# A change to a kernel

A Trainium2 kernel in raw Bass. Each change is traced through the code before it is run; then its result is given, and at the end why.

## The inputs

From the reference program:

~~~python
D_MODEL = 2048
BATCH = 1
SEQ = 256
DEPTH = 1
HEAD_DIM = 64
HEADS_PER_MIXER = 8
N_MIXERS = 4
MIX_WIDTH = N_MIXERS * HEADS_PER_MIXER * HEAD_DIM
D_FF = 4 * D_MODEL
QBLK = 128
EPS = 1e-6
NEG = -1e30
BIG = 1e30
N_BUCKETS = 32
MAX_EXACT = 16
MAX_DISTANCE = 4096
N_BIAS_HEADS = 3 * HEADS_PER_MIXER
NSA_KV_GROUPS = 2
NSA_Q_PER_GROUP = HEADS_PER_MIXER // NSA_KV_GROUPS
NSA_KV_WIDTH = NSA_KV_GROUPS * HEAD_DIM
NSA_CMP_LEN = 32
NSA_CMP_STRIDE = 16
NSA_CMP_HIDDEN = 256
NSA_SEL_LEN = 64
NSA_TOP_N = 16
NSA_WINDOW = 512
MOBA_BLOCK = 256
MOBA_TOPK = 3
LONGNET_PATTERNS = ((128, 1), (512, 4), (2048, 16))
GW = HEADS_PER_MIXER * HEAD_DIM
PROJ_SIZES = (
    GW, NSA_KV_WIDTH, NSA_KV_WIDTH, NSA_KV_WIDTH, NSA_KV_WIDTH, NSA_KV_WIDTH, NSA_KV_WIDTH, 3 * HEADS_PER_MIXER,
    GW, GW, GW,
    GW, GW, GW, HEADS_PER_MIXER,
    GW, GW, GW,
)
PROJ_WIDTH = 5920
DEPTH_2 = 2
CHUNK = 64
NEG_2 = -1e30
CONV_K = 4
HD_A = 128
W_A = D_MODEL // 2
H_A = W_A // HD_A
H_B = 4
def setup_inputs(seed=0):
    out = dict(first_inputs(seed))
    for name, value in second_inputs(seed + 1).items():
        if name != "x":
            out[name + "_2"] = value
    return out
def setup_inputs(seed=0):
    import zlib
    import numpy as np
    out = dict(_drawn_inputs(seed))
    spreads = {}
    factors = {'ev_qn_gain_2': 8.0,
     'ev_kn_gain_2': 8.0,
     'ev_rel_bias_2': 8.0,
     'od_conv_c_b_2': 6.641,
     'od_gate_b_2': 3.353,
     'od_onorm_2': 6.022}
    for name, (base, spread) in spreads.items():
        noise = np.random.default_rng([zlib.crc32(name.encode()), seed]).standard_normal(out[name].shape)
        drawn = base * np.exp(spread * noise) if base else spread * noise
        out[name] = jnp.asarray(drawn.astype(out[name].dtype))
    for name, factor in factors.items():
        out[name] = (out[name] * factor).astype(out[name].dtype)
    return out
~~~

## The kernel

This version passes the check below. Parts that the changes do not touch are left out, as marked.

~~~python
from contextlib import ExitStack
import math
import numpy as np
import concourse.bass as bass
from concourse import mybir
F32 = mybir.dt.float32
F32R = mybir.dt.float32r
BF16 = mybir.dt.bfloat16
ALU = mybir.AluOpType
ACT = mybir.ActivationFunctionType
AX = mybir.AxisListType.X
P = 128
T = 256
TT = T // P
D = 2048
DC = D // P
EPS = 1e-6
NEG = -1e30
HD = 64
HEADS = 8
GRAN = 2
# ... lines 22 to 25 left out
N_CMP = 15
# ... lines 27 to 49 left out
    rows = np.arange(T).reshape(TT, P).T
# ... lines 51 to 70 left out
    col, batches, rows = {}, [[]], 0
# ... lines 72 to 79 left out
VEC_COL, VEC_BATCHES = vector_columns()
# ... lines 81 to 90 left out
class Engine:
    def __init__(self, name, engine, sem, chained):
        self.name, self.e, self.sem, self.chained = name, engine, sem, chained
        self.count, self.met = 0, {}
        self.other = 0
    def wait(self, *tickets):
        for t in tickets:
            if t is None:
                continue
            if isinstance(t, list):
                self.wait(*t)
                continue
            sem, value = t
            assert value > 0
            if self.met.get(id(sem), 0) < value:
                self.met[id(sem)] = value
                self.e.wait_ge(sem, value)
    def op(self, make, after=(), signal=True, stream=False, alone=False):
        self.wait(*after)
        if self.chained and self.count and not (stream or alone):
            self.wait((self.sem, self.count))
        if not signal:
            make(self.e)
            return None
        self.count += 1
        if not stream:
            self.other = self.count
        make(self.e).then_inc(self.sem, 1)
        return (self.sem, self.count)
    def last(self):
        return (self.sem, self.count) if self.count else None
    def last_other(self):
        return (self.sem, self.other) if self.other else None
class Program:
    def __init__(self, nc, ctx, dram):
        self.nc, self.ctx, self.dram = nc, ctx, dram
        self.pe = Engine("tensor", nc.tensor, self.semaphore("pe_done"), False)
        self.dve = Engine("vector", nc.vector, self.semaphore("dve_done"), True)
        self.act = Engine("scalar", nc.scalar, self.semaphore("act_done"), True)
        self.pool = Engine("gpsimd", nc.gpsimd, self.semaphore("pool_done"), True)
        self.sp = Engine("sync", nc.sync, self.semaphore("sp_done"), False)
        self.raw = self.sbuf("w_raw", [P, RAW_SLOTS, GRAN * 512], F32)
        self.w_hi = self.sbuf("w_hi", [P, SPLIT_SLOTS, GRAN * 512], F32R)
        self.w_lo = self.sbuf("w_lo", [P, SPLIT_SLOTS, GRAN * 512], F32R)
        self.raw_sem = [self.semaphore(f"w_raw_landed{i}") for i in range(RAW_SLOTS)]
        self.raw_used = [[] for _ in range(RAW_SLOTS)]
        self.split_used = [None] * SPLIT_SLOTS
        self.tiles = []
        self.split = []
        self.products = {}
        self.n_used = 0
        self.chunk_ready = {}
        self.x_read = {}
        self.XA = (self.sbuf("xa_hi", [P, DC, T], F32R), self.sbuf("xa_lo", [P, DC, T], F32R))
        self.XB = (self.sbuf("xb_hi", [P, DC, T], F32R), self.sbuf("xb_lo", [P, DC, T], F32R))
        self.g_bank = [[self.psum(f"gemm{s}{t}") for t in range(TT)] for s in range(2)]
        self.g_read = [[None, None], [None, None]]
        self.bank = [self.psum(f"bank{i}") for i in range(4)]
        self.n_group = 0
        self.n_misc = 0
        self.stores = []
        self.later = []
    def semaphore(self, name):
        return self.ctx.enter_context(self.nc.semaphore(name))
    def sbuf(self, name, shape, dt=F32):
        return self.ctx.enter_context(self.nc.sbuf_tensor(name, shape, dt))
    def psum(self, name):
        return self.ctx.enter_context(self.nc.psum_tensor(name, [P, 512], F32))
    def dma(self, pairs, after=(), store=False):
        sem = self.semaphore(f"moved{self.n_misc}")
        self.n_misc += 1
        self.pool.wait(*after)
        for to, frm in pairs:
            self.pool.e.dma_start(to, frm).then_inc(sem, 16)
        t = (sem, 16 * len(pairs))
        if store:
            self.stores.append(t)
        return t
    def marks(self):
        return [e.last_other() for e in (self.pe, self.dve, self.act, self.pool)]
    def settle(self):
        marks = self.marks()
        yield
        yield
        for e in (self.pe, self.dve, self.act, self.pool):
            e.wait(*marks)
    def barrier(self, *more):
        marks = [*more, *[e.last_other() for e in (self.pe, self.dve, self.act, self.pool)]]
        for e in (self.pe, self.dve, self.act, self.pool):
            e.wait(*marks)
        return marks
    def plan(self, name, weight, rows, cols, groups):
        self.products[name] = (len(self.tiles), len(rows), groups)
        for c0, w in groups:
# ... lines 185 to 188 left out
    def split_tile(self):
# ... lines 190 to 192 left out
        self.sp.wait(*self.raw_used[slot])
        piece = self.raw[:, slot, 0:GRAN * w]
        self.sp.e.dma_start(piece.rearrange("p (c n) -> p c n", c=GRAN), src).then_inc(self.raw_sem[slot], 16)
        landed = (self.raw_sem[slot], 16 * (i // RAW_SLOTS + 1))
        hi, lo = self.w_hi[:, s, 0:GRAN * w], self.w_lo[:, s, 0:GRAN * w]
# ... lines 198 to 208 left out
        for g, (c0, w) in enumerate(groups):
# ... lines 210 to 246 left out
def interleave(main, side, per=1):
    due = 0.0
    for _ in main:
        due += per
        while due >= 1:
            next(side, None)
            due -= 1
    for _ in side:
        pass
def fill(main, side):
    for n in main:
        for _ in range(n or 0):
            next(side, None)
    for _ in side:
        pass
def run(gen):
    for _ in gen:
# ... lines 264 to 266 left out
def pipeline(items, stages, stride=2, until=None):
    state = [dict() for _ in items]
    for slot in range(stride * (len(items) - 1) + len(stages)):
        if until is not None and slot % stride == 0 and slot // stride < len(items):
            while not until(items[slot // stride]):
                yield
        for s in reversed(range(len(stages))):
            i = (slot - s) // stride
            if 0 <= i < len(items) and stride * i + s == slot:
# ... lines 276 to 284 stand in the diff
        self.stat = self.sbuf("stat", [P, 256])
        self.spare = self.sbuf("spare", [P, T])
        self.arena = self.sbuf("arena", [P, ARENA])
        self.bank_read = [None] * 4
        self.attn_n = 0
# ... lines 290 to 295 stand in the diff
        d = self.dram
        w = d["w_in"][0]
        self.plan("in0", w, range(DC), 0, [(0, 512), (512, 512), (1024, 280)])
        self.plan("in1", w, range(DC), 1304, even_split(1536))
        self.plan("in2", w, range(DC), 2840, even_split(1544))
        self.plan("in3", w, range(DC), 4384, even_split(1536))
        self.plan("out_a", d["w_out"][0], range(12), 0, even_split(D))
        self.plan("out_b", d["w_out"][0], range(12, 16), 0, even_split(D))
# ... lines 304 to 321 left out
    def c(self, name, rows=P, lo=0, hi=None):
        at, w = CONST_COLS[name]
        return self.const[0:rows, at + lo:at + (w if hi is None else hi)]
    def view(self, at, *dims, rows=P):
        n = int(np.prod(dims))
        assert at + n <= ARENA, (at, n)
        v = self.arena[0:rows, at:at + n]
        if len(dims) == 1:
            return v
        names = "abcd"[:len(dims)]
# ... lines 332 to 363 stand in the diff
        one = self.dve.op(lambda e: e.memset(self.view(U_AT, 24, rows=64)[32:33, :], 1.0))
        got = self.dma([(ext[0:32, :], self.dram["rel_bias"]), (sel, self.dram["buckets"])], after=[one])
        for _ in range(4):
            yield
        res = self.view(U_AT + 1056, 2, BIAS_W, rows=16)
        tickets = []
        for i, (h0, n) in enumerate(((0, 16), (16, 8))):
            t = self.pe.op(lambda e, i=i, h0=h0, n=n: e.matmul(
                self.bank[i][0:n, :], ext[:, h0:h0 + n], sel[:, i * BIAS_W:(i + 1) * BIAS_W],
                start=True, stop=True), after=[got, one, self.bank_read[i]])
            tickets.append(self.dve.op(lambda e, i=i, n=n: e.tensor_copy(res[0:n, i, :], self.bank[i][0:n, :]),
                                       after=[t]))
            self.bank_read[i] = tickets[-1]
        sc = self.scratch["bias"]
        self.bias_stored = self.dma([(sc[0:16, :], res[:, 0, :]), (sc[16:24, :], res[0:8, 1, :])],
                                    after=tickets, store=True)
        self.pool.wait(self.bias_stored)
        yield
    def to_x(self, src, n_chunks, x, chunk0, gain=None, after=(), banks=(2, 3), free=None):
        x_hi, x_lo = x
        xn = "A" if x is self.XA else "B"
        for e in (self.act, self.dve):
            e.wait(self.x_read.get(xn) if free is None else free)
        for c in range(0, n_chunks, 2):
# ... lines 388 to 396 left out
            if gain is None:
                hi = x_hi[:, k:k + m, :].rearrange("p a t -> p (a t)")
                lo = x_lo[:, k:k + m, :].rearrange("p a t -> p (a t)")
                r = self.act.op(lambda e, hi=hi, bank=bank, m=m: e.activation(hi, bank[:, 0:m * T], ACT.Copy), after=[t],
                                alone=True)
# ... lines 402 to 418 left out
    def squares(self, xs, ss, g, junk, after=()):
        for tt in range(TT):
# ... lines 421 to 423 left out
    def row_rstd(self, ss, out, after=()):
        self.dve.op(lambda e: e.tensor_reduce(out, ss, AX, ALU.add), after=[*after, self.act.last_other()])
        t = self.dve.op(lambda e: e.tensor_scalar(out, out, 1.0 / D, EPS, ALU.mult, ALU.add))
        t = self.act.op(lambda e: e.activation(out, out, ACT.Sqrt), after=[t])
        return self.dve.op(lambda e: e.reciprocal(out, out), after=[t])
    def ss(self, i):
        return self.stat[:, 224 + 8 * i:232 + 8 * i].rearrange("p (t g) -> p t g", t=TT)
    def r(self, i):
        return self.stat[:, 208 + 2 * i:210 + 2 * i]
# ... lines 433 to 435 left out
        self.squares(xs, self.ss(1), g, junk, after=after)
    def lead_in(self, product, prepare, xs, gain, junk, r):
        ready = [prepare(0), prepare(1)]
        free = self.x_read.get("A", [])
        for g in range(4):
            self.feed(xs, g, gain, junk, ready[g], free)
            if g + 2 < 4:
                ready.append(prepare(g + 2))
# ... lines 444 to 446 left out
        self.r_ready = self.row_rstd(self.ss(1), r)
    def add_normed(self, y, x, grow_r):
# ... lines 449 to 456 stand in the diff
            out = []
            for tt in range(TT):
                yc = y[:, tt, c0:c0 + w]
# ... lines 460 to 468 stand in the diff
        grow = self.view(at, D)
        row = self.dram[name][0, :]
        return grow, self.dma([(grow, bass.AP(row.tensor, row.offset, [[0, P], [1, D]]))], after=after)
    def evac_copy(self, dst, r=None):
        def evacuate(g, c0, w, banks, after):
            out = []
            for tt in range(TT):
                out.append(self.act.op(lambda e: e.activation(
                    dst(tt, c0, w), banks[tt][:, 0:w], ACT.Copy, scale=1.0 if r is None else r[:, tt:tt + 1]),
# ... lines 478 to 480 left out
    def behind(self, marks, evac, here=None):
        def evacuate(g, c0, w, banks, after):
            self.act.wait(*marks)
# ... lines 484 to 493 left out
    def evac_nsa(self, buf, r):
        plain = self.evac_copy(lambda tt, c0, w: buf[:, tt, c0:c0 + w], r)
        def evacuate(g, c0, w, banks, after):
# ... lines 497 to 499 left out
            for tt in range(TT):
                dst = buf[:, tt, 0:512].rearrange("p (r g d) -> p g r d", g=2, d=HD)
                src = banks[tt][:, :].rearrange("p (g r d) -> p g r d", g=2, d=HD)
                for g2 in range(2):
                    out.append(self.act.op(lambda e, g2=g2: e.activation(dst[:, g2], src[:, g2], ACT.Copy,
                                                                     scale=r[:, tt:tt + 1]),
# ... lines 506 to 508 left out
    def transposed_pairs(self, src, n, dst, scale=None, after=(), parts=P):
# ... lines 510 to 528 left out
    def attention(self, heads, qk, bias, value, hd, finish, ready, pbuf):
# ... lines 530 to 591 left out
        def result(h, st):
            n = st["n"]
            ri = self.stat[:, 48 + 4 * (n % 4):50 + 4 * (n % 4)]
            dve.op(lambda e: e.reciprocal(ri, st["r"]), after=[st["e"]], alone=True)
            dve.wait(st["w"])
            self.bank_read[2] = finish(h, st["o"], ri)
        yield from pipeline(heads, [scores, maximum, exponent, turn, keep, weigh, result])
    def block_one(self):
        dram = self.dram
# ... lines 601 to 619 stand in the diff
                    self.act.wait(*self.mixed.get(m - 2, ()))
                    return copy(g, c0, w, banks, after)
                copy = self.evac_copy(lambda tt, c0, w: bufs[m % 2][:, tt, c0:c0 + w], self.r(0))
                yield from self.gemm(f"in{m}", self.XA, range(DC), evacuate, lambda: m == 1 or m - 2 in self.mixed)
                projected.append(m)
            yield from self.gemm("out_a", self.XB, range(12),
                                 self.evac_copy(lambda tt, c0, w: mixacc[:, tt, c0:c0 + w]))
        def mixers():
            for m, mixer in enumerate((self.nsa, self.moba, self.fox, self.dilated)):
# ... lines 629 to 644 stand in the diff
    def up(self, j):
        r = self.r(1)
        def evacuate(g, c0, w, banks, after):
# ... lines 648 to 650 left out
            out = [self.act.op(lambda e: e.activation(h[:, tt, :], banks[tt][:, :], ACT.Relu,
                                                      scale=r[:, tt:tt + 1]), alone=True,
# ... lines 653 to 665 left out
    def mlp(self, x, up):
# ... lines 667 to 676 left out
        grow, got = self.gain_row("g_mlp_post", 4096, [self.act.last(), self.dve.last(), self.pe.last()])
        junk = self.view(6144, 512)
        self.act.wait(self.pe.last_other(), self.pool.last_other())
        down(7, self.evac_normed(y, y, grow, junk, [got]))
        self.row_rstd(self.ss(0), self.r(4))
        even = self.even_first(x)
# ... lines 683 to 695 left out
        return u, self.dma([(u, src)], after=[self.bias_stored, self.pe.last()])
# ... lines 697 to 725 left out
        u, got = self.toeplitz(m)
        yield from self.plain_mixer(buf, self.bias_terms(u), [got], m)
    def dilated(self, buf, m):
        u, got = self.toeplitz(2)
        yield from self.plain_mixer(buf, self.bias_terms(u), [got], m)
    def log_sigmoid(self, x, tmp, after=()):
# ... lines 732 to 737 left out
    def fox(self, buf, m):
        fb = self.view(U_AT, 16, rows=8)
        got = self.dma([(fb[:, 0:1], self.dram["fox_bias"].rearrange("o h -> h o"))], after=[self.pe.last()])
# ... lines 741 to 745 left out
        for tt in range(TT):
# ... lines 747 to 749 left out
        self.dve.wait(got)
        r = self.dve.op(lambda e: e.tensor_scalar(f, self.bank[3][0:8, 0:T], fb[:, 0:1], None, ALU.add), after=[t])
        self.bank_read[3] = r
# ... lines 753 to 765 left out
    def sigmoid(self, out, x, after=()):
# ... lines 767 to 769 left out
        dram = self.dram
# ... lines 771 to 776 left out
        rows = lambda name: dram[name][0].rearrange("(c p) n -> p c n", p=P)
# ... lines 778 to 833 left out
        zeroed = self.pool.op(lambda e: e.memset(uc_all, 0.0), after=[self.pe.last_other()])
# ... lines 835 to 839 left out
        blk = self.view(R_AT + 4608, DC, 2, N_CMP)
        hid = self.view(R_AT + 5088, 2, 2 * N_CMP)
        tm = self.view(R_AT + 5148, 2, 2 * N_CMP)
        for which, x2 in enumerate(x2s):
# ... lines 844 to 895 left out
        for tt in range(TT):
# ... lines 897 to 917 left out
        for tt in range(TT):
# ... lines 919 to 932 left out
        for tt in range(TT):
# ... lines 934 to 947 left out
        self.bank_read[2] = self.dve.last()
        self.s_free = [self.dve.last()] * 2
        self.bank_read[3] = self.dve.last()
        yield from self.mixer_out(o_sb, m)
    def turn_in_place(self, buf, col, scales, dst_bank, after=()):
        bank = self.bank[dst_bank]
# ... lines 954 to 962 left out
        self.bank_read[dst_bank] = r
        return r
    def head_rstd(self, rows, n, tmp, out, eps_scale, after=()):
# ... lines 966 to 970 left out
    def silu_twice(self, x, tmp, after=()):
        t = self.act.op(lambda e: e.activation(tmp, x, ACT.Tanh, scale=0.5), after=[*after, self.dve.last()])
        return self.dve.op(lambda e: e.scalar_tensor_tensor(x, tmp, 1.0, x, ALU.add, ALU.mult), after=[t])
    def even_first(self, x):
        a = self.view(EV_A, TT, 4096)
        copy = self.evac_copy(lambda tt, c0, w: a[:, tt, c0:c0 + w], self.r(2))
        def evacuate(g, c0, w, banks, after):
            self.act.wait(self.x_stored, self.dve.last_other())
# ... lines 979 to 983 left out
    def even_layer(self, first):
        a = self.view(EV_A, TT, 4096)
        xs = self.scratch["x"].rearrange("(t p) d -> p t d", p=P)
        b = self.view(EV_B, TT, 3072)
        g = self.view(EV_A, TT, 2056)
        acc = self.view(EV_A + 4112, TT, D)
        r = self.r(2)
        run(first)
        def rel():
            yield from self.settle()
            yield from self.rel_attention(a)
        interleave(self.gemm("ev_b", self.XA, range(DC), self.evac_copy(lambda tt, c0, w: b[:, tt, c0:c0 + w], r)),
                   rel())
        here = []
        def rows():
            yield from self.settle()
            yield from self.mlstm_rows(b, g, self.landing(here))
        interleave(self.gemm("ev_g", self.XA, range(DC), self.behind(self.marks(), self.evac_copy(
            lambda tt, c0, w: g[:, tt, c0:c0 + w], r), here)), rows())
        def heads():
            yield from self.settle()
            yield from self.mlstm(b, g)
        interleave(self.gemm("ev_out_a", self.XB, range(8), self.behind(self.marks(), self.evac_copy(
            lambda tt, c0, w: acc[:, tt, c0:c0 + w]))), heads(), EV_PACE)
        marks = self.barrier()
        x = self.view(EV_B, TT, D)
        got = self.dma([(x, xs)], after=[*marks, self.x_stored])
        junk = self.view(EV_B + 4096, 512)
        summed = [self.pool.op(lambda e: e.tensor_tensor(x[:, :, g * 512:(g + 1) * 512], x[:, :, g * 512:(g + 1) * 512],
                                                         acc[:, :, g * 512:(g + 1) * 512], ALU.add), after=[got])
                  for g in range(4)]
        xa_free = self.x_read["A"]
        def evacuate(g, c0, w, banks, after):
            out = [self.dve.op(lambda e: e.tensor_tensor(x[:, tt, c0:c0 + w], banks[tt][:, 0:w], x[:, tt, c0:c0 + w],
                                                         ALU.add), after=[after, summed[g]]) for tt in range(TT)]
            def turn():
                self.feed(x, g, self.v("od_norm_2", 0, DC), junk, [out[-1]], xa_free)
                if g == 3:
                    self.r_ready = self.row_rstd(self.ss(1), self.r(3))
                    self.store_x(x, self.x_stored)
            self.later.append([2, turn])
            return out
        run(self.gemm("ev_out_b", self.XB, range(8, 16), evacuate))
    def rel_attention(self, a):
        tmp = self.view(U_AT2, 2048)
        st = self.stat[:, 64:96].rearrange("p (t h) -> p t h", t=TT)
        for tt in range(TT):
# ... lines 1031 to 1039 left out
        for tt in range(TT):
# ... lines 1041 to 1045 left out
        got = self.dma([(u, bass.AP(src.tensor, src.offset + 129, [[1, P], [w, HEADS], [1, T]]))],
                       after=[self.dve.last(), self.act.last()])
# ... lines 1048 to 1071 left out
    def mlstm_rows(self, b, g, landed):
        dram = self.dram
        HB, DB = 4, 256
        rows = self.view(U_AT2, 5, T, rows=4)
        full = self.view(U_AT2 + 5 * T, T)
        bias = self.stat[0:4, 200:202]
        w = dram["ev_if_bias_2"]
        got = self.dma([(bias[:, k:k + 1], w[:, HB * k:HB * (k + 1)].rearrange("o h -> h o")) for k in range(2)])
# ... lines 1080 to 1087 left out
        bank = self.bank[3]
# ... lines 1089 to 1096 left out
        self.bank_read[3] = r
# ... lines 1098 to 1107 left out
        for _ in range(6):
            yield
        for k, row in enumerate((ng, em)):
            for tt in range(TT):
                s = self.pe.op(lambda e: e.transpose(bank[:, (k * TT + tt) * 4:(k * TT + tt + 1) * 4],
                                                     row[:, tt * P:(tt + 1) * P], self.c("ident", 4, 0, 4)),
                               after=[t, self.bank_read[3]])
        cols = self.stat[:, 64:80]
        t_cols = self.dve.op(lambda e: e.tensor_copy(cols, bank[:, 0:16]), after=[s])
        self.bank_read[3] = t_cols
        yield
    def mlstm(self, b, g):
        HB, DB = 4, 256
# ... lines 1121 to 1132 stand in the diff
        pbuf, ptbuf = self.view(PBUF2, 384), self.view(PBUF2 + 384, 384)
        o_sb = self.view(PBUF2 + 768, TT, DB)
# ... lines 1135 to 1141 stand in the diff
                for j, (lh, rh) in enumerate(terms):
                    t = pe.op(lambda e: e.matmul(dbank[:, i * P:(i + 1) * P], lh, rh, start=(j == 0),
                                                 stop=(j == len(terms) - 1)))
            for i, (qb, kb) in enumerate(blocks):
                for dc in range(2):
                    c = h * DB + dc * P
# ... lines 1148 to 1150 left out
            act.wait(prev[0])
# ... lines 1152 to 1155 left out
            for k, (lo, hi) in enumerate(((0, P), (P, 3 * P))):
                t2 = dve.op(lambda e: e.tensor_tensor_reduce(
                    out=pbuf[:, lo:hi], in0=sbank[:, lo:hi], in1=pbuf[:, lo:hi], scale=1.0, scalar=0.0,
                    op0=ALU.mult, op1=ALU.add, accum_out=den[:, k:k + 1]), after=[t, s])
# ... lines 1160 to 1164 left out
            d = dve.op(lambda e: e.tensor_scalar(den, den, 0.25, None, ALU.mult))
            yield
            for i in range(3):
# ... lines 1168 to 1173 stand in the diff
            yield
            for qb, terms in ((0, ((0, 0),)), (1, ((1, 1), (2, 0)))):
                for j, (i, kb) in enumerate(terms):
                    s = pe.op(lambda e: e.matmul(o[:, qb, :], ptbuf[:, i * P:(i + 1) * P],
                                                 b[:, kb, 2048 + h * DB:2048 + (h + 1) * DB], start=(j == 0),
                                                 stop=(j == len(terms) - 1)), after=[t, self.bank_read[2]])
            prev[1] = s
# ... lines 1181 to 1192 left out
    def odd_layer(self):
# ... lines 1194 to 1197 left out
        def evacuate(g, c0, w, banks, after):
            self.act.wait(self.x_stored, self.dve.last_other(), self.pe.last_other())
            return copy(g, c0, w, banks, after)
        run(self.gemm("od_c", self.XA, range(DC), evacuate))
        self.barrier()
# ... lines 1203 to 1205 left out
        def evacuate(g, c0, w, banks, after):
            out = []
            for tt in range(TT):
                for lo, hi, dst, off in ((c0, min(c0 + w, 3072), qkv, 0), (max(c0, 3072), c0 + w, zab, 3072)):
                    if hi > lo:
                        out.append(self.act.op(lambda e: e.activation(
                            dst[:, tt, lo - off:hi - off], banks[tt][:, lo - c0:hi - c0], ACT.Copy,
                            scale=r[:, tt:tt + 1]), after=[after, self.r_ready]))
# ... lines 1214 to 1221 left out
        self.barrier()
        ys = self.scratch["y"].rearrange("(t p) d -> p t d", p=P)
        stage = [self.view(OD_T + i * 1024, TT, 512) for i in range(2)]
        got = [self.dma([(stage[i], xs[:, :, i * 512:(i + 1) * 512])]) for i in range(2)]
# ... lines 1226 to 1240 left out
        marks = [e.last_other() for e in (self.pe, self.dve, self.act)]
        for g in range(4):
            cols = slice(g * 512, (g + 1) * 512)
            y_here.append(self.dma([(y[:, :, cols], ys[:, :, cols])], after=[*marks, y_stored[g]]))
        def finish(g, c0, w, banks, after):
            r = [self.dve.op(lambda e: e.tensor_tensor(y[:, tt, c0:c0 + w], banks[tt][:, 0:w], y[:, tt, c0:c0 + w],
                                                       ALU.add), after=[after, y_here[g]]) for tt in range(TT)]
            dst = self.out[0][:, c0:c0 + w].rearrange("(t p) d -> p t d", p=P)
# ... lines 1249 to 1260 stand in the diff
        self.dve.op(lambda e: e.tensor_scalar(out, x, sign, 0.0, ALU.mult, ALU.max))
        t = self.dve.op(lambda e: e.tensor_tensor(tmp, tmp, x, ALU.min))
        t = self.act.op(lambda e: e.activation(tmp, tmp, ACT.Exp), after=[t])
        t = self.act.op(lambda e: e.activation(tmp, tmp, ACT.Ln, bias=1.0))
        return self.dve.op(lambda e: e.tensor_tensor(out, out, tmp, ALU.add), after=[t])
    def rg_lru(self, c):
        NB = 8
        dve, act, pe = self.dve, self.act, self.pe
        a_all = self.view(OD_C + 4096, NB, T)
        m_all = self.view(OD_C + 6144, NB, T)
        gw = self.view(OD_C + 8192, NB, T)
        got = self.dma([(gw, self.dram["od_gate_w_2"][0].rearrange("n c d -> c n d"))],
                       after=[self.dve.last(), self.act.last(), self.pe.last()])
        sp = self.stat[:, 100:108]
# ... lines 1275 to 1280 left out
        def turn(n, st):
# ... lines 1282 to 1284 left out
            for half, col in ((0, n * P), (1, 1024 + n * P)):
                for tt in range(TT):
                    st["t"] = pe.op(lambda e: e.transpose(
                        st["bank"][:, half * T + tt * P:half * T + (tt + 1) * P], c[:, tt, col:col + P],
# ... lines 1289 to 1300 stand in the diff
            for half in range(2):
                st["t"] = pe.op(lambda e: e.matmul(st["g"][:, half * T:(half + 1) * T], gw[:, n, half * P:(half + 1) * P],
                                                   st["x"], start=True, stop=True), after=[st["c"]])
        def squash(n, st):
            g, a, x = st["g"], a_all[:, n, :], st["x"]
            ig = c[:, :, n * P:(n + 1) * P]
            act.op(lambda e: e.activation(a, g[:, 0:T], ACT.Tanh, bias=hgb[:, n:n + 1], scale=0.5), after=[st["t"], ready])
            t = act.op(lambda e: e.activation(ig, g[:, T:2 * T].rearrange("p (t n) -> p t n", t=TT), ACT.Tanh,
                                              bias=hgb[:, 8 + n:9 + n], scale=0.5))
# ... lines 1310 to 1331 left out
        marks = self.marks()
        act.wait(self.x_read["B"], *marks)
        for n0 in range(0, NB, 2):
            blocks = slice(n0, n0 + 2)
            th = a_all[:, blocks, :].rearrange("p n (t k) -> p n t k", t=TT)
# ... lines 1337 to 1352 left out
    def square_sums(self, rows, n, junk, out, after=()):
# ... lines 1354 to 1357 left out
    def rstd(self, out, scale, after=()):
# ... lines 1359 to 1363 left out
        ident = self.c("ident")
# ... lines 1365 to 1398 left out
        got = self.dma([(alog, self.dram["od_a_log_2"].rearrange("o h -> h o")),
                        (dtb, self.dram["od_dt_bias_2"].rearrange("o h -> h o"))])
        full = self.view(OD_F, T)
        a8, t8, s8 = (self.view(OD_F + (1 + i) * T, T, rows=8) for i in range(3))
        bank = self.bank[3]
        for tt in range(TT):
            t = pe.op(lambda e: e.transpose(bank[0:8, tt * P:(tt + 1) * P], zab[:, tt, 1024:1032], ident),
                      after=[self.bank_read[3]])
        self.bank_read[3] = dve.op(lambda e: e.tensor_scalar(a8, bank[0:8, 0:T], dtb, None, ALU.add), after=[t, got])
# ... lines 1408 to 1412 left out
        for tt in range(TT):
# ... lines 1414 to 1418 left out
        for _ in range(6):
            yield
        for k, row in enumerate((full[0:8, 0:P], full[0:8, P:T], a8[:, 0:P])):
# ... lines 1422 to 1433 left out
        st = self.stat[:, 64:96].rearrange("p (t h) -> p t h", t=TT)
# ... lines 1435 to 1454 left out
        for tt in range(TT):
            self.silu_twice(zab[:, tt, 0:1024], self.view(OD_T, 1024), after=[dve.last()])
            yield
    def delta_core(self, qkv, zab):
        dve, act, pe = self.dve, self.act, self.pe
        ident = self.c("ident")
# ... lines 1461 to 1465 left out
        Q = 4
        for h0 in range(0, HEADS, Q):
            self.barrier()
# ... lines 1469 to 1478 left out
            self.barrier()
            yield 1
            A = [self.view(OD_M + tt * 2560, Q, P) for tt in range(TT)]
            X = [self.view(OD_M + tt * 2560 + 512, Q, P) for tt in range(TT)]
            Y = [self.view(OD_M + tt * 2560 + 1024, Q, P) for tt in range(TT)]
            B = [self.view(OD_M + tt * 2560 + 1536, Q, P) for tt in range(TT)]
            L = [self.view(OD_M + tt * 2560 + 2048, Q, P) for tt in range(TT)]
            S = [self.view(OD_S + tt * 512, Q, P) for tt in range(TT)]
            exps, a_ready, b_ready = [None, None], [None, None], [None, None]
            for tt in range(TT):
                tok = slice(tt * P, (tt + 1) * P)
                b0, b1 = self.bank[2 * tt], self.bank[2 * tt + 1]
# ... lines 1491 to 1500 left out
                for i, h in enumerate(heads):
                    k = tt * 8 + h
                    act.op(lambda e: e.activation(A[tt][:, i, :], b0[:, i * P:(i + 1) * P], ACT.Exp,
                                                  bias=dec[:, k:k + 1]), after=[t])
                for i, h in enumerate(heads):
                    k = tt * 8 + h
                    g = act.op(lambda e: e.activation(S[tt][:, i, :], b1[:, i * P:(i + 1) * P], ACT.Exp,
                                                      bias=ndec[:, k:k + 1]))
                exps[tt] = g
            yield 1
            for tt in range(TT):
                tok = slice(tt * P, (tt + 1) * P)
                b0, b1 = self.bank[2 * tt], self.bank[2 * tt + 1]
                for i, h in enumerate(heads):
                    ks = kT[:, i, tok]
                    pe.op(lambda e: e.matmul(b0[:, i * P:(i + 1) * P], ks, ks, start=True, stop=True), after=[exps[tt]])
# ... lines 1517 to 1529 stand in the diff
            hs = slice(2048 + h0 * P, 2048 + (h0 + Q) * P)
            kcol = slice(1024 + h0 * P, 1024 + (h0 + Q) * P)
            eye = ident.unsqueeze(1).to_broadcast([P, Q, P])
            first = self.c("level0").unsqueeze(1).to_broadcast([P, Q, P])
            l_ready = [joined(1, tt, [a_ready[tt]]) for tt in range(TT)]
            y_ready = [None, None]
            for tt in range(TT):
                b0 = self.bank[2 * tt]
                pe.wait(self.bank_read[2 * tt])
                t = dve.op(lambda e: e.tensor_tensor(B[tt], A[tt], first, ALU.mult))
                for i in range(Q):
# ... lines 1541 to 1547 stand in the diff
            def tokens(tt, sl):
                return qkv[:, tt, sl].rearrange("p (i n) -> p i n", i=Q)
            kbe, kd = kT[:, 0:2, :], kT[:, 2:4, :]
            kbe, kd = (k.rearrange("p a (b n) -> p (a b) n", n=P) for k in (kbe, kd))
            vb = A
            for lv in range(1, N_LEVELS):
# ... lines 1554 to 1558 left out
                for tt in range(TT):
                    b0 = self.bank[2 * tt]
# ... lines 1561 to 1569 left out
                for tt in range(TT):
                    b0, b1 = self.bank[2 * tt], self.bank[2 * tt + 1]
# ... lines 1572 to 1585 left out
            self.barrier()
# ... lines 1587 to 1619 left out
    def delta_out(self, qkv, zab, free):
        dve = self.dve
        st = self.stat[:, 64:80].rearrange("p (t h) -> p t h", t=TT)
        half = self.stat[:, 80:88]
        marks = self.barrier()
        for tt in range(TT):
# ... lines 1626 to 1630 left out
        for h in range(0, HEADS, 4):
            cols = slice(h * P, (h + 4) * P)
# ... lines 1633 to 1642 left out
    def finish_all(self):
        self.sp.wait(*self.stores)
        for e in (self.pe, self.dve, self.act, self.pool):
            self.sp.wait(e.last())
PROJ_A, PROJ_B = 0, 3088
OSB = 6176
# ... lines 1649 to 1651 left out
R_AT = PBUF + 1536
# ... lines 1653 to 1655 left out
PBUF2 = U_AT2 + 2048
EV_O = PBUF2 + 1536
# ... lines 1658 to 1662 left out
OD_S = OD_K + 1024
OD_M = OD_S + 1024
MIX_PACE = 1.7
# ... lines 1666 to 1678 stand in the diff
            "ev_if_bias_2", "ev_qn_gain_2", "ev_kn_gain_2", "ev_rel_bias_2", "ev_w_out_2", "od_norm_2", "od_w_in_2",
            "od_conv_c_w_2", "od_conv_c_b_2", "od_gate_w_2", "od_gate_b_2", "od_lambda_2", "od_conv_d_w_2",
            "od_a_log_2", "od_dt_bias_2", "od_onorm_2", "od_w_out_2"]
def kernel(**inputs):
    import concourse.bacc as bacc
    from concourse.bass_utils import run_bass_kernel_spmd
    nc = bacc.Bacc("TRN2", target_bir_lowering=False, num_devices=1)
    arrays, dram = {}, {}
    for name in IN_NAMES:
        a = np.ascontiguousarray(inputs[name])
        arrays[f"in_{name}"] = a
        dram[name] = nc.dram_tensor(f"in_{name}", a.shape, F32, kind="ExternalInput").ap()
    for name, a in (("consts", CONSTS), ("buckets", BUCKETS)):
        arrays[f"in_{name}"] = a
        dram[name] = nc.dram_tensor(f"in_{name}", a.shape, F32, kind="ExternalInput").ap()
    out = nc.dram_tensor("out_0", (1, T, D), F32, kind="ExternalOutput").ap()
# ... lines 1695 to 1700 stand in the diff
~~~

## The check

Each version is built for the chip and then run in the instruction-level simulator with its race detector on. The run must end, and the outputs must be finite and agree with the reference within bounds. A version can fail by a data race, a semaphore race, a deadlock, NaN or inf, wrong values, a read of memory that it has not written, or a refusal by the build. The simulator fills memory that was never written with NaN and refuses most reads of bytes that still belong to an earlier tile.

## Change 1, to the kernel above

~~~diff
--- before.py
+++ after.py
@@ -276,9 +276,9 @@
                 stages[s](items[i], state[i])
         yield
 class Kernel(Program):
-    def __init__(self, nc, ctx, dram, out, scratch):
+    def __init__(self, nc, ctx, dram, out, scratch, stop):
         super().__init__(nc, ctx, dram)
-        self.out, self.scratch = out, scratch
+        self.out, self.scratch, self.stop = out, scratch, stop
         self.const = self.sbuf("const", [P, CONSTS.shape[1]])
         self.vec = self.sbuf("vec", [P, len(VEC_BATCHES) * P])
         self.masks_bf = self.sbuf("masks_bf", [P, 3 * P], BF16)
@@ -290,6 +290,7 @@
         self.plan_all()
         self.s_free = [None, None]
         self.p_free = [None, None]
+        self.gained = [None] * 4
         self.n_hid, self.hid_read, self.down_done = 0, [None, None], {}
         self.pt_free = [None, None]
     def plan_all(self):
@@ -332,32 +333,53 @@
         return v.rearrange(f"p ({' '.join(names)}) -> p {' '.join(names)}", **{k: d for k, d in zip(names, dims)})
     def v(self, name, i=0, n=1):
         return self.vec[:, VEC_COL[name] + i:VEC_COL[name] + i + n]
-    def load_constants(self):
-        got = self.dma([(self.const[:, :], self.dram["consts"])])
-        rows = self.view(0, len(VEC_BATCHES), P)
-        zeroed = self.dve.op(lambda e: e.memset(rows, 0.0))
+    def load_first(self):
+        ident, n = self.c("ident"), DC
+        row = self.dram["g_mix_pre"].rearrange("o (a p) -> (o a) p", p=P)
+        rows = self.vector_rows()[0:n, 0, :]
+        sem = self.semaphore("first_landed")
+        self.sp.e.dma_start(ident, self.dram["consts"][:, 0:P]).then_inc(sem, 16)
+        self.sp.e.dma_start(rows, row).then_inc(sem, 16)
+        return rows, (sem, 32)
+    def first_gain(self, rows, got):
+        bank, n = self.bank[3], DC
+        t = self.pe.op(lambda e: e.transpose(bank[:, 0:n], rows, self.c("ident", n, 0, n)), after=[got])
+        return self.dve.op(lambda e: e.tensor_copy(self.vec[:, 0:n], bank[:, 0:n]), after=[t])
+    def vector_rows(self):
+        return self.view(OSB + 480, len(VEC_BATCHES), P)
+    def load_rest(self):
+        sem = self.semaphore("constants_landed")
+        self.sp.e.dma_start(self.const[:, P:], self.dram["consts"][:, P:]).then_inc(sem, 16)
+        got = (sem, 16)
+        rows = self.vector_rows()
         pairs = []
         for b, batch in enumerate(VEC_BATCHES):
             for name, n, r in batch:
                 src = self.dram[name]
-                if name == "cmp_pe":
+                if name == "g_mix_pre":
+                    continue
+                elif name == "cmp_pe":
                     src = src[0].rearrange("(a b) d -> a (b d)", b=2)
                 elif name in ("od_conv_c_w_2", "od_conv_d_w_2"):
                     src = src[0].rearrange("j (a p) -> (j a) p", p=P)
                 else:
                     src = src.rearrange("o (a p) -> (o a) p", p=P)
                 pairs.append((rows[r:r + n, b, :], src))
-        vecs = self.dma(pairs, after=[zeroed])
-        self.const_ready = got
-        for b in range(len(VEC_BATCHES)):
-            t = self.pe.op(lambda e, b=b: e.transpose(self.bank[3][:, b * P:(b + 1) * P], rows[:, b, :],
-                                                      self.c("ident")), after=[got, vecs])
-        w = len(VEC_BATCHES) * P
-        self.dve.op(lambda e: e.tensor_copy(self.vec[:, :], self.bank[3][:, 0:w]), after=[t])
+        vecs = self.dma(pairs)
+        for _ in range(4):
+            yield
         for i, name in enumerate(("ident", "causal", "chunkmask")):
             self.act.op(lambda e, i=i, name=name: e.activation(self.masks_bf[:, i * P:(i + 1) * P],
                                                                self.c(name), ACT.Copy), after=[got])
-        self.barrier()
+        bank = self.bank[3]
+        for b, batch in enumerate(VEC_BATCHES):
+            n = sum(x[1] for x in batch)
+            t = self.pe.op(lambda e, b=b: e.transpose(bank[:, b * P:b * P + n], rows[0:n, b, :],
+                                                      self.c("ident", n, 0, n)), after=[got, vecs, self.bank_read[3]])
+        for b, batch in enumerate(VEC_BATCHES):
+            lo, hi = b * P + (DC if b == 0 else 0), b * P + sum(x[1] for x in batch)
+            self.bank_read[3] = self.dve.op(lambda e: e.tensor_copy(self.vec[:, lo:hi], bank[:, lo:hi]), after=[t])
+        yield
     def bias_rows(self):
         ext = self.view(U_AT, 24, rows=33)
         sel = self.view(U_AT + 32, 1024, rows=33)
@@ -449,8 +471,8 @@
         def prepare(g):
             cols = slice(g * 512, (g + 1) * 512)
             return [self.dve.op(lambda e: e.scalar_tensor_tensor(x[:, tt, cols], y[:, tt, cols], grow_r[:, tt:tt + 1],
-                                                                 x[:, tt, cols], ALU.mult, ALU.add))
-                    for tt in range(TT)]
+                                                                 x[:, tt, cols], ALU.mult, ALU.add),
+                                after=[self.gained[g]], alone=True) for tt in range(TT)]
         return prepare
     def evac_normed(self, y, acc, grow, junk, after=()):
         def evacuate(g, c0, w, banks, done):
@@ -460,9 +482,9 @@
                 out.append(self.dve.op(lambda e: e.tensor_tensor(yc, banks[tt][:, 0:w], acc[:, tt, c0:c0 + w], ALU.add),
                                        after=[done, *after]))
             t = self.squares(y, self.ss(0), g, junk, after=[out[-1]])
-            for tt in range(TT):
-                yc = y[:, tt, c0:c0 + w]
-                self.dve.op(lambda e: e.tensor_tensor(yc, yc, grow[:, c0:c0 + w], ALU.mult), after=[t])
+            yc = y[:, :, c0:c0 + w]
+            self.gained[g] = self.pool.op(lambda e: e.tensor_tensor(
+                yc, yc, grow[:, c0:c0 + w].unsqueeze(1).to_broadcast([P, TT, w]), ALU.mult), after=[t])
             return out
         return evacuate
     def gain_row(self, name, at, after):
@@ -601,19 +623,25 @@
         xin = self.view(R_AT, TT, D)
         xd = dram["x"][0].rearrange("(t p) d -> p t d", p=P)
         landed = []
+        rows, got = self.load_first()
         for g in range(4):
             cols = slice(g * 512, (g + 1) * 512)
             landed.append(self.semaphore(f"x_landed{g}"))
             self.sp.e.dma_start(xin[:, :, cols], xd[:, :, cols]).then_inc(landed[g], 16)
-        self.load_constants()
+        self.bank_read[3] = self.first_gain(rows, got)
+        self.act.wait(self.bank_read[3])
         bufs = [self.view(PROJ_A, TT, 1544), self.view(PROJ_B, TT, 1544)]
         mixacc = self.view(R_AT, TT, D)
         first = self.gemm("in0", self.XA, range(DC), self.evac_nsa(bufs[0], self.r(0)))
         self.lead_in(first, lambda g: [(landed[g], 16)], xin, self.v("g_mix_pre", 0, DC), self.view(JUNK, 512),
                      self.r(0))
-        interleave(first, self.bias_rows())
+        def tables():
+            yield from self.load_rest()
+            yield from self.bias_rows()
+        interleave(first, tables())
         self.barrier(self.bias_stored)
         projected, self.mixed = [0], {}
+        x1, x1_here = self.view(0, TT, D), []
         def products():
             for m in (1, 2, 3):
                 def evacuate(g, c0, w, banks, after):
@@ -629,16 +657,18 @@
                 while m not in projected:
                     yield
                 yield from self.settle()
+                if m == 3:
+                    x1_here.append(self.dma([(x1[:, 0, :], xd[:, 0, :])]))
                 yield from mixer(bufs[m % 2], m)
                 self.mixed.setdefault(m, self.marks())
         interleave(products(), mixers(), MIX_PACE)
         marks = self.marks()
-        x1 = self.view(0, TT, D)
-        got = self.dma([(x1, xd)], after=marks)
         grow, got_g = self.gain_row("g_mix_post", 4096, marks)
+        x1_here.append(self.dma([(x1[:, 1, :], xd[:, 1, :])], after=marks))
         junk = self.view(JUNK, 512)
         run(self.gemm("out_b", self.XB, range(12, 16), self.evac_normed(mixacc, mixacc, grow, junk, [got_g, marks])))
-        self.row_rstd(self.ss(0), self.r(4), after=[got])
+        self.row_rstd(self.ss(0), self.r(4))
+        self.dve.wait(*x1_here)
         up = self.up(0)
         self.lead_in(up, self.add_normed(mixacc, x1, self.r(4)), x1, self.v("g_mlp_pre", 0, DC), junk, self.r(1))
         return self.mlp(x1, up)
@@ -1121,12 +1151,11 @@
         full = self.view(U_AT2 + 5 * T, T)
         cols = self.stat[:, 64:80]
         ngc, emc = (cols[:, 8 * k:8 * k + 8].rearrange("p (t h) -> p t h", t=TT) for k in range(2))
-        th = self.view(PBUF2, 1024)
-        for tt in range(TT):
-            o, z = g[:, tt, 0:1024], g[:, tt, 1024:2048]
+        th = self.view(EV_O, TT, DB)
+        def gate(h):
+            o, z = (g[:, :, c + h * DB:c + (h + 1) * DB] for c in (0, 1024))
             self.silu_twice(z, th)
             self.silu_gate(o, z, th)
-            yield
         ident_bf, causal_bf = self.masks_bf[:, 0:P], self.masks_bf[:, P:2 * P]
         blocks = ((0, 0), (1, 1), (1, 0))
         pe, dve, act = self.pe, self.dve, self.act
@@ -1135,7 +1164,7 @@
         prev = [None, None]
         for h in range(HB):
             dbank, sbank, obank = self.bank[0], self.bank[1], self.bank[2]
-            pe.wait(dve.last_other())
+            pe.wait(prev[1])
             for i, (qb, kb) in enumerate(blocks):
                 terms = ([] if i == 2 else [(ident_bf, causal_bf)]) + [
                     (self.c("ident", P, h, h + 1).to_broadcast([P, P]), full[:, kb * P:(kb + 1) * P])]
@@ -1168,6 +1197,7 @@
                 t = pe.op(lambda e: e.transpose(dbank[:, i * P:(i + 1) * P], pbuf[:, i * P:(i + 1) * P],
                                                 self.c("ident")), after=[t2])
             prev[0] = t
+            gate(h)
             yield
             t = act.op(lambda e: e.activation(ptbuf, dbank[:, 0:3 * P], ACT.Copy), after=[t, prev[1]])
             o = obank[:, :].rearrange("p (t d) -> p t d", t=TT)
@@ -1249,12 +1279,15 @@
             self.dma([(dst, y[:, :, c0:c0 + w])], after=r, store=True)
             return r
         run(self.gemm("od_out_b", self.XB, range(8, 16), finish))
-    def conv(self, out, bank, weight, blk, n_blk, after=()):
+    def conv(self, out, bank, weight, blk, n_blk, bias=None, after=()):
         tap = lambda j: self.v(weight, j * n_blk + blk)
-        t = self.dve.op(lambda e: e.tensor_scalar(out, bank[:, 0:T], tap(3), None, ALU.mult), after=after, alone=True)
+        if bias is None:
+            t = self.act.op(lambda e: e.activation(out, bank[:, 0:T], ACT.Copy, scale=tap(3)), after=after)
+        else:
+            t = self.act.op(lambda e: e.activation(out, bank[:, 0:T], ACT.Identity, scale=tap(3), bias=bias), after=after)
         for s in (1, 2, 3):
             t = self.dve.op(lambda e: e.scalar_tensor_tensor(out[:, s:T], bank[:, 0:T - s], tap(3 - s), out[:, s:T],
-                                                             ALU.mult, ALU.add))
+                                                             ALU.mult, ALU.add), after=[t])
         return t
     def softplus(self, out, x, tmp, sign=1.0):
         self.dve.op(lambda e: e.tensor_scalar(tmp, x, -1.0, None, ALU.mult))
@@ -1289,12 +1322,11 @@
                         self.c("ident")))
         def convolve(n, st):
             st["x"] = x = m_all[:, n, :]
-            self.conv(x, st["bank"], "od_conv_c_w_2", n, NB, after=[st["t"]])
-            dve.op(lambda e: e.tensor_scalar(x, x, self.v("od_conv_c_b_2", n), None, ALU.add))
-            st["c"] = dve.op(lambda e: e.tensor_copy(
+            self.conv(x, st["bank"], "od_conv_c_w_2", n, NB, self.v("od_conv_c_b_2", n), after=[st["t"]])
+            st["c"] = dve.last_other()
+            self.bank_read[n % 2] = act.op(lambda e: e.activation(
                 c[:, :, 1024 + n * P:1024 + (n + 1) * P],
-                st["bank"][:, T:2 * T].rearrange("p (t n) -> p t n", t=TT)))
-            self.bank_read[n % 2] = st["c"]
+                st["bank"][:, T:2 * T].rearrange("p (t n) -> p t n", t=TT), ACT.Copy), after=[st["c"]])
         def gates(n, st):
             pe.wait(self.bank_read[2 + n % 2], got)
             st["g"] = self.bank[2 + n % 2]
@@ -1517,13 +1549,11 @@
                     t = pe.op(lambda e: e.matmul(b1[:, i * P:(i + 1) * P], ks, qkv[:, tt, h * P:(h + 1) * P],
                                                  start=True, stop=True))
                 for i, h in enumerate(heads):
-                    dve.op(lambda e: e.scalar_tensor_tensor(A[tt][:, i, :], b0[:, i * P:(i + 1) * P],
+                    t_a = dve.op(lambda e: e.scalar_tensor_tensor(A[tt][:, i, :], b0[:, i * P:(i + 1) * P],
                                                             beta[:, tt, h:h + 1], A[tt][:, i, :], ALU.mult, ALU.mult),
-                           after=[t])
-                t = dve.op(lambda e: e.tensor_tensor(S[tt], b1[:, :].rearrange("p (i n) -> p i n", i=Q), S[tt], ALU.mult))
-                self.bank_read[2 * tt] = self.bank_read[2 * tt + 1] = t
-                a_ready[tt] = t
-                yield
+                           after=[t], alone=i > 0)
+                a_ready[tt] = self.bank_read[2 * tt] = t_a
+            yield 1
             def joined(lv, tt, after):
                 mask = self.c(f"level{lv}").unsqueeze(1).to_broadcast([P, Q, P])
                 return self.pool.op(lambda e: e.tensor_tensor(L[tt], A[tt], mask, ALU.mult), after=after)
@@ -1541,7 +1571,11 @@
                     t2 = pe.op(lambda e: e.transpose(b0[:, i * P:(i + 1) * P], B[tt][:, i, :], ident), after=[t])
                 dve.op(lambda e: e.tensor_tensor(X[tt], eye, B[tt], ALU.subtract), after=[t2])
                 y_ready[tt] = self.bank_read[2 * tt] = dve.op(lambda e: e.tensor_tensor(
-                    Y[tt], eye, b0[:, :].rearrange("p (i n) -> p i n", i=Q), ALU.subtract))
+                    Y[tt], eye, b0[:, :].rearrange("p (i n) -> p i n", i=Q), ALU.subtract), alone=True)
+            for tt in range(TT):
+                b1 = self.bank[2 * tt + 1]
+                self.bank_read[2 * tt + 1] = dve.op(lambda e: e.tensor_tensor(
+                    S[tt], b1[:, :].rearrange("p (i n) -> p i n", i=Q), S[tt], ALU.mult))
             yield 1
             def col(x, tt):
                 return x[:, tt, h0:h0 + Q].unsqueeze(2).to_broadcast([P, Q, P])
@@ -1666,13 +1700,17 @@
 EV_PACE = 1.25
 OD_PACE = 1.25
 ARENA = 18560
-def build(nc, dram, out, scratch):
+def build(nc, dram, out, scratch, stop=99, dump=None):
     with ExitStack() as ctx:
-        k = Kernel(nc, ctx, dram, out, scratch)
+        k = Kernel(nc, ctx, dram, out, scratch, stop)
         even = k.block_one()
-        k.even_layer(even)
-        k.odd_layer()
+        if stop > 1:
+            k.even_layer(even)
+        if stop > 2:
+            k.odd_layer()
         k.barrier()
+        if dump is not None:
+            dump(k)
         k.finish_all()
 IN_NAMES = ["x", "w_in", "w_out", "g_mix_pre", "g_mix_post", "g_mlp_pre", "g_mlp_post", "w_up", "w_down", "cmp_pe",
             "phik_w1", "phik_w2", "phiv_w1", "phiv_w2", "fox_bias", "rel_bias", "ev_norm_2", "ev_w_in_2",
@@ -1695,6 +1733,8 @@
     scratch = {"x": nc.dram_tensor("x_between", (T, D), F32, kind="Internal").ap(),
                "y": nc.dram_tensor("y_between", (T, D), F32, kind="Internal").ap(),
                "bias": nc.dram_tensor("bias_by_distance", (24, BIAS_W), F32, kind="Internal").ap()}
-    build(nc, dram, out, scratch)
+    build(nc, dram, out, scratch, **EXTRA(nc))
     r = run_bass_kernel_spmd(nc, [arrays], core_ids=[0])
     return r.results[0]["out_0"]
+def EXTRA(nc):
+    return {}
~~~

### Trace

1. Hunks in order.
 - `Kernel.__init__`: stores `stop` and adds `self.gained = [None] * 4`.
 - `load_constants` becomes `load_first`, `first_gain`, `vector_rows` and `load_rest`. These touch `const`, `vec`, arena from OSB+480, bank 3, and semaphores `first_landed` and `constants_landed`.
 - `add_normed.prepare`: DVE ops gain `after=[self.gained[g]], alone=True`.
 - `evac_normed`: the gain multiply moves from DVE to Pool.
 - `block_one`: new load order, and `x1` is fetched in two halves.
 - `mlstm`: gating goes per head with `th` at EV_O, and `pe.wait(prev[1])` replaces a DVE wait.
 - `conv`: the first tap moves to ACT, with an optional bias. `convolve` copies its bank with ACT.
 - `delta_core`: the S multiply moves later, and the A multiplies take `alone=i > 0`.
 - `build`: `stop=99, dump=None`, and `EXTRA` returns {}.

2. `load_first`: two SP DMAs each add 16 to one semaphore, and the ticket is (sem, 32). The Trainium skill's DMA page says only the full count means landed; 32 is the full count of both. PE waits for it, transposes 16 rows into `bank[:, 0:16]`, and DVE copies to `vec[:, 0:16]`. The ident and gain columns must both be first in their tables; those layouts are left out. ACT waits on the copy through `self.act.wait(self.bank_read[3])`.

3. `load_rest`: does it clobber something live? The rows start at 6176+480 = 6656. `bufs[0]` ends at 3088, so in0's evacuation stays clear. JUNK's address is left out. The 16 rows already present are skipped with `continue`. The zero memset is gone, but the transposes now read only `rows[0:n, b, :]`, with n the batch's total, so unwritten rows are not read. Bank 3 may be in use by the lead-in, and `self.bank_read[3]` is waited for. The DVE copies wait on the last transpose; matmuls complete in program order, so one ticket covers all batches. For batch 0 the copy starts at DC = 16 and leaves the early gain alone.

4. Removed barrier after the constants: who reads `masks_bf` and `const[:, P:]`? `interleave(first, tables())` drains `tables`, then `self.barrier(self.bias_stored)` takes ACT's `last_other`, which includes the mask copies. The PE transposes waited for `got`. Closed.

5. Could the new SP and Pool order hang? Every wait names a ticket created earlier in the tracing order, so no cycle forms. All increments named are issued before the wait is written.

6. `x1[:, 0, :]` covers arena 0 to 2048, fetched at m == 3. `bufs[0]` served mixer 2, and mixer 3 uses `bufs[1]` from 3088. The DMA follows `yield from self.settle()`, whose marks are taken after mixer 2 was issued and are waited for by Pool, the issuer. The second half, 2048 to 4096, crosses `bufs[1]` and waits for `marks`. `grow` is at 4096 to 6144. DVE waits for both halves with `self.dve.wait(*x1_here)`. Closed.

7. `evac_normed`: Pool writes `yc` for both token tiles, in SBUF, after `t`. `t` is the squares ticket; `squares` was called with `after=[out[-1]]`, and DVE had waited for `grow` in `*after`. So Pool is behind the DVE adds, the squares and the gain row. The operand is `[P, TT, w]` with a broadcast, and no PSUM is involved. Closed.

8. `prepare`: what does it read, and who wrote it? It reads `y` (Pool, `gained[g]`), `x` (DMA, waited for) and `grow_r[:, tt:tt + 1]`, that is `self.r(4)`. In `block_one` the order is `self.row_rstd(self.ss(0), self.r(4))`, then `self.dve.wait(*x1_here)`, then `self.lead_in(...)`. The last op of `row_rstd` is `self.dve.op(lambda e: e.reciprocal(out, out), after=[t])` on DVE, and its returned ticket is dropped. `lead_in` opens with `ready = [prepare(0), prepare(1)]`.

9. Does any wait order the reciprocal before that read? `op` waits for its own engine only under `if self.chained and self.count and not (stream or alone)`. Before the change `prepare` had neither flag, so DVE waited for (dve_done, count), which is the reciprocal. Now `alone=True` skips it. If the reciprocal's ticket is N, `prepare(0)` at tt = 0 takes N+1 with no wait for N. `gained[0]` is a Pool ticket taken during the gemm, before `row_rstd` was issued, so it cannot carry the reciprocal. `x1_here` are DMA tickets, also earlier. For g = 3, `gained[3]` also depends only on the squares.

10. Could queue order suffice? ScalarE and VectorE queues are FIFO, but the Trainium skill's page on VectorE perf modes says the DRAIN does not make a same-engine read-after-write safe. Its measured case is a `[P,1]` statistic used as the very next op's per-partition scalar, read stale in every trial. That is this shape: a `[P, 2]` reciprocal, then its column as a pointer scalar. Only an intervening DVE op or a semaphore removes it, and no DVE op lies between in the printed lines of `block_one`. `self.up(0)` sits between, and part of its body is left out; the printed part only builds an evacuation closure. So the pair is unordered on every schedule.

11. The second site, in `mlp`, has `self.row_rstd(self.ss(0), self.r(4))` followed by `self.even_first(x)`. The lead-in there is in left-out lines, so it is not counted.

12. `mlstm`: `pe.wait(prev[1])`. For h = 1, `prev[1]` is the weigh matmul of head 0, which waited for ACT's copy out of dbank. sbank's DVE reads precede the transposes through `after=[t2]`. For h = 0 it is None, but `settle` in `heads` made PE wait for DVE's marks. `th` at EV_O is written by ACT after `self.dve.last()`; other users of EV_O are left out.

13. `conv` in `convolve`: ACT writes `x` after the transposes, and DVE's tap s = 1 waits for ACT's ticket; s = 2 and 3 chain. `st["c"]` is the s = 3 ticket. The ACT copy waits for it, then overwrites columns of `c` already transposed, and its ticket becomes `bank_read`. ACT and DVE never read the bank together here. The bias is added once, with the same value. Closed for this caller; the delta callers are left out.

14. `delta_core`: A multiplies for i = 1 to 3 touch disjoint slices and share i = 0's waits, and `t` carries `exps[tt]`. S reads b1 after DVE has waited for that same `t`. The printed PE work between uses only b0. `Y` with `alone=True` reads b0, for which the preceding X op waited on `t2`, and does not read X. These flags hold because no operand is fresh from DVE, unlike `prepare`.

15. Weighing: the loads, Pool multiply, ACT conv and S move close on printed lines, apart from left-out parts. The one unprotected pair is the DVE reciprocal writing `self.r(4)` and the DVE `scalar_tensor_tensor` reading it, first met entering the MLP of the first block. It is a read-after-write that no semaphore orders. With the race detector on it should be reported before any value comparison. The remaining doubt is whether the detector counts two instructions of one engine as unordered. The forecast is a data race.

Verdict before the run: it fails with a data race (chance of passing: 22 in 100).

### Result

The version failed with a data race.

~~~text
RaceCondition: Single-core race (core 0)
READ(stat) without proper synchronization with prior op WRITE(stat) which is DVE instruction #460, but this READ is only synchronized with DVE instructions through #459.
Prior Instruction I-5202 : DVE Reciprocal wait:S[dve_done]>=459 out=[dt.float32@stat_set+216:[[256, 128], [1, 2]]] in=[dt.float32@stat_set+216:[[256, 128], [1, 2]]]  update:S[dve_done]++1
Current Instruction I-5206 : DVE TensorScalarPtr wait:S[pool_done]>=2 out=[dt.float32@arena_set:[[18560, 128], [1, 512]]] in=[dt.float32@arena_set+12832:[[18560, 128], [1, 512]], dt.float32@stat_set+216:[[256, 128], [1, 1]], dt.float32@arena_set:[[18560, 128], [1, 512]]] op0=AluOpType.mult reverse0=False op1=AluOpType.add reverse1=False apply_transpose=False is_tensor_scalar_addr=False is_scalar_tensor_tensor=True is_tensor_tensor_scan=False negate_second_output=False  update:S[dve_done]++1
~~~

## Trying a fix

Step 9 found it, and step 10 why queue order does not help: DVE instruction #460 is the `reciprocal` on `self.r(4)`, stat+216, and I-5206 is `prepare(0)` at tt = 0, covered only through #459. The first `prepare` op needs its own-engine wait; both `lead_in` callers share that line.

~~~diff
--- before.py
+++ after.py
@@ -473,5 +473,5 @@
             return [self.dve.op(lambda e: e.scalar_tensor_tensor(x[:, tt, cols], y[:, tt, cols], grow_r[:, tt:tt + 1],
                                                                  x[:, tt, cols], ALU.mult, ALU.add),
-                                after=[self.gained[g]], alone=True) for tt in range(TT)]
+                                after=[self.gained[g]], alone=g + tt > 0) for tt in range(TT)]
         return prepare
     def evac_normed(self, y, acc, grow, junk, after=()):
~~~

`lead_in` calls `prepare(0)` first, so its tt = 0 op now waits for every earlier DVE ticket, #460 included, and the later ops follow that wait in the queue on disjoint slices of `x`. The wait names an already issued op, so no deadlock can form. The MLP exit is likely closed by the same line. Unrun code after this point remains the risk: `th` at `EV_O`, the delta callers of `conv`, and the late S multiply. Chance of passing: 80 in 100.

The patched version passed the check.

The pass bears out the added wait: only `prepare(0)` at tt = 0 takes it, and the other ops keep their exemption. The patched version was not run on a chip. The patch cures the fault and gives up only the first op's freedom to start before earlier DVE work ends. "both `lead_in` callers share that line" is wrong for the printed callers: `block_one` calls `lead_in` twice, and its first call passes `lambda g: [(landed[g], 16)]`, so only its second reaches the patched line. For `mlp`, whose lead-in is left out, it is a guess. No other printed place needs mending.

## Why change 1 failed

The rule that decides the case is in the Trainium skill's VectorE page: the DRAIN does not make a same-engine read-after-write safe. One measured case is a `[P,1]` statistic read stale as the next op's scalar. Before the change, the own-engine wait in `op` protected these lines, since `prepare` passed neither `stream` nor `alone`. A chip would likely be harmed too (not run).

The trace in hindsight. The forecast was right, by the real cause. Steps 9 and 10 decided it. One statement in step 10 is false: "Only an intervening DVE op or a semaphore removes it"; the page gives a third remedy, `NEURON_RT_DBG_FORCE_STRICT_ORDERING=1`.
Step 15's doubt, whether the detector counts two instructions of one engine as unordered, is settled for a DVE write and a later DVE read of the same bytes: without a wait or an explicit drain it does.
Steps 2, 3 and 10 to 13 met left-out lines: the table layouts, JUNK's address, part of `up`, the lead-in in `mlp`, other users of EV_O, the delta callers of `conv`. The patched version keeps those parts and met no failure in them. The runs showed no second fault.

To carry over. When a DVE op is exempted from its own-engine wait, check each operand, a per-partition scalar above all, for an earlier DVE write, and check that a wait on this op, or on one before it in the DVE's queue, covers that write.
